# A change to a kernel

A Trainium2 kernel in Tile. Each change is traced through the code before it is run; then its result is given, and at the end why.

## The inputs

From the reference program:

~~~python
D_MODEL = 1024
BATCH = 1
SEQ = 1024
DEPTH = 2
GRID_W = 64
CTX_LEN = 256
N_MIXERS = 2
N_Q_HEADS = 16
N_KV_HEADS = 4
HEAD_DIM = 128
ATTN_WIDTH = N_Q_HEADS * HEAD_DIM
KV_WIDTH = N_KV_HEADS * HEAD_DIM
ATTN_PROJ = 2 * ATTN_WIDTH + 2 * KV_WIDTH
WINDOW = 128
BLOCK = 128
ROPE_BASE = 10000.0
CONV_WIDTH = 2 * D_MODEL
CONV_PROJ = 3 * CONV_WIDTH
CONV_K = 31
EPS = 1e-6
kernel_name = "hybrid_swa_sink_conformer_prefix_dit"
_drawn_inputs = setup_inputs
def setup_inputs(seed: int = 0) -> dict:
    key = jax.random.key(seed)
    ks = jax.random.split(key, 20)
    n_attn = (DEPTH + N_MIXERS - 1) // N_MIXERS
    n_conv = DEPTH // N_MIXERS
    nrm = jax.random.normal
    f32 = jnp.float32
    return {
        "x": nrm(ks[0], (BATCH, SEQ, D_MODEL), f32),
        "c": nrm(ks[1], (BATCH, D_MODEL), f32),
        "ctx": nrm(ks[2], (BATCH, CTX_LEN, D_MODEL), f32),
        "c_ctx": nrm(ks[3], (D_MODEL,), f32),
        "ada_w": nrm(ks[4], (DEPTH, D_MODEL, 3 * D_MODEL), f32) * D_MODEL ** -0.5,
        "ada_b": nrm(ks[5], (DEPTH, 3 * D_MODEL), f32) * 0.01,
        "norm_g": 1.0 + 0.01 * nrm(ks[6], (DEPTH, D_MODEL), f32),
        "attn_w_in": nrm(ks[7], (n_attn, D_MODEL, ATTN_PROJ), f32) * D_MODEL ** -0.5,
        "attn_sink": nrm(ks[8], (n_attn, N_Q_HEADS), f32) * 0.5,
        "attn_w_out": nrm(ks[9], (n_attn, ATTN_WIDTH, D_MODEL), f32) * ATTN_WIDTH ** -0.5,
        "conv_w_in": nrm(ks[10], (n_conv, D_MODEL, CONV_PROJ), f32) * D_MODEL ** -0.5,
        "conv_b_in": nrm(ks[11], (n_conv, CONV_PROJ), f32) * 0.01,
        "conv_dw_w": nrm(ks[12], (n_conv, CONV_K, CONV_WIDTH), f32) * CONV_K ** -0.5,
        "conv_dw_b": nrm(ks[13], (n_conv, CONV_WIDTH), f32) * 0.01,
        "conv_ln_g": 1.0 + 0.01 * nrm(ks[14], (n_conv, CONV_WIDTH), f32),
        "conv_ln_b": nrm(ks[15], (n_conv, CONV_WIDTH), f32) * 0.01,
        "conv_w_out": nrm(ks[16], (n_conv, CONV_WIDTH, D_MODEL), f32) * CONV_WIDTH ** -0.5,
        "final_g": 1.0 + 0.01 * nrm(ks[17], (D_MODEL,), f32),
    }
def setup_inputs(seed=0):
    import zlib
    import numpy as np
    out = dict(_drawn_inputs(seed))
    spreads = {}
    factors = {'ada_b': 5.506,
     'norm_g': 8.0,
     'attn_sink': 8.0,
     'conv_b_in': 54.106,
     'conv_dw_b': 64.0,
     'conv_ln_g': 64.0,
     'conv_ln_b': 64.0,
     'final_g': 31.974}
    for name, (base, spread) in spreads.items():
        noise = np.random.default_rng([zlib.crc32(name.encode()), seed]).standard_normal(out[name].shape)
        drawn = base * np.exp(spread * noise) if base else spread * noise
        out[name] = __import__('jax').numpy.asarray(drawn.astype(out[name].dtype))
    for name, factor in factors.items():
        out[name] = (out[name] * factor).astype(out[name].dtype)
    return out
~~~

## The kernel

This version passes the check below. Parts that the changes do not touch are left out, as marked.

~~~python
from contextlib import ExitStack
from collections import deque
import numpy as np
import concourse.bass as bass
import concourse.tile as tile
from concourse import mybir
from concourse._compat import with_exitstack
F32 = mybir.dt.float32
F32R = mybir.dt.float32r
AF = mybir.ActivationFunctionType
ALU = mybir.AluOpType
P = 128
D = 1024
T = 1024
CT = 256
KT = D // P
NH = 16
NG = 4
HD = 128
AW = NH * HD
KW = NG * HD
CW = 2 * D
NJ = CW // P
TAPS = 31
EPS = 1e-6
SCALE = HD ** -0.5
NEG = -1.0e30
TB = T // P
ADA_FP = ((0, 0), (0, 1), (0, 2), (0, 3), (1, 0), (1, 1), (2, 0), (2, 1))
ADA_G = ()
FILL = (12, 15, 11, 12)
DEFER = 6
EARLY = 2
FIRST = 5
EARLY_ROWS = 7
EARLY_FROM = 1
KEEP = 8
BYBLOCK = 3
ZV = (1, 4, 7)
P_COST = 1.5
D_COST = 0.75
JSPLIT = 15
ZFROM = 8
EA = 2
LOWS = 5
LATE_FROM = 7
LN_AT = (1, 6, 7)
LN1_AT = ((0, 2), (1, 0), (1, 1))
class Pages:
    def __init__(self, pool, n, tag, words):
        self.pool, self.tag, self.words = pool, tag, words
        self.free_ = deque(range(n))
        self.at = {}
        self.count = 0
    def alloc(self, dt, shape=None, name="pg"):
        if not self.free_:
            raise RuntimeError(str([t[1].name for t in self.at.values()]))
        i = self.free_.popleft()
        self.count += 1
        t = self.pool.tile([P] + list(shape or [self.words]), dt, tag=f"{self.tag}{i}",
                           name=f"{name}_{self.tag}_{self.count}", bufs=1)
        self.at[id(t)] = (i, t)
        return t
    def free(self, *ts):
        for t in ts:
            i, _ = self.at.pop(id(t))
            self.free_.append(i)
class InOrder:
    def __init__(self, tc, eng):
        self.tc, self.eng, self.on = tc, eng, False
    def __getattr__(self, name):
        f = getattr(self.eng, name)
        def call(*a, **k):
            r = f(*a, **k)
            return self.tc.keep_in_program_order(r) if self.on else r
        return call
@with_exitstack
def backbone_kernel(
    ctx_stack: ExitStack,
    tc: tile.TileContext,
    x, c, ctx, c_ctx, ada_w, ada_b, norm_g, attn_w_in, attn_sink, attn_w_out,
    conv_w_in, conv_b_in, conv_dw_w, conv_dw_b, conv_ln_g, conv_ln_b, conv_w_out, final_g,
    k_cos, k_sin, k_mask, k_ident, k_sel,
    out,
):
    nc = tc.nc
    V, A, G, PE, SY = (InOrder(tc, e) for e in (nc.vector, nc.scalar, nc.gpsimd, nc.tensor, nc.sync))
    def pin(which):
        for k, e in zip("VAGPS", (V, A, G, PE, SY)):
            e.on = k in which
    PSUM = bass.MemoryType.PSUM
    cpool = ctx_stack.enter_context(tc.tile_pool(name="cpool", bufs=1))
    pgpool = ctx_stack.enter_context(tc.tile_pool(name="pages", bufs=1))
    ps = ctx_stack.enter_context(tc.tile_pool(name="ps", bufs=2, space=PSUM))
    dr = ctx_stack.enter_context(tc.tile_pool(name="dr", bufs=1, space=bass.MemoryType.DRAM))
    pg = Pages(pgpool, 45, "page", 1024)
    hp = Pages(pgpool, 6, "half", 528)
    uid = [0]
    def nm(s):
        uid[0] += 1
        return f"{s}_{uid[0]}"
    def ps_s():
        return ps.tile([P, 1024], F32, tag="s", name=nm("pss"), bufs=2)
    oflip = [0]
    def ps_o(i=None):
        if i is None:
            oflip[0] ^= 1
            i = oflip[0]
        return ps.tile([P, 512], F32, tag=f"o{i}", name=nm("pso"), bufs=1)
    def ps_g():
        return ps.tile([P, 512], F32, tag="g", name=nm("psg"), bufs=2)
    flip = [0]
    def ps_og():
        flip[0] ^= 1
        return ps_o() if flip[0] else ps_g()
    def ctile(shape, dt, name):
        return cpool.tile(shape, dt, tag=name, name=name, bufs=1)
    def small(shape, dt=F32, name="sm", bufs=2):
        return cpool.tile(shape, dt, tag=f"{name}", name=nm(name), bufs=bufs)
    def act(out, in_, func, **kw):
        return A.activation(out=out, in_=in_, func=func, **kw)
    def tt(eng, out, a, b, op):
        return eng.tensor_tensor(out=out, in0=a, in1=b, op=op)
    def stt(out, in0, scalar, in1, op0, op1):
        return V.scalar_tensor_tensor(out=out, in0=in0, scalar=scalar, in1=in1, op0=op0, op1=op1)
    def split_lo(eng, lo, full, hi):
        return tt(eng, lo, full, hi.bitcast(F32), ALU.subtract)
    ident = ctile([P, P], F32, "ident")
# ... lines 129 to 138 left out
    SY.dma_start(out=crow[0:8], in_=c.rearrange("o (r p) -> (o r) p", p=P))
    SY.dma_start(out=crow[8:16], in_=c_ctx.rearrange("(r p) -> r p", p=P))
# ... lines 141 to 143 left out
    G.memset(ones, 1.0)
    def rstd_of(ssum, n, width, between=lambda: None):
        ms = small([P, width], name=f"ms{width}")
        V.tensor_scalar(out=ms, in0=ssum, scalar1=1.0 / n, scalar2=EPS, op0=ALU.mult, op1=ALU.add)
# ... lines 148 to 154 left out
        tt(V, q, q, ms, ALU.mult)
        V.tensor_scalar(out=q, in0=q, scalar1=-0.5, scalar2=1.5, op0=ALU.mult, op1=ALU.add)
        r2 = small([P, width], name=f"r2{width}")
        tt(V, r2, r, q, ALU.mult)
        return r2
    def mm3(o, wh, wl, rh, rl, start, stop):
        PE.matmul(o, wh, rh, start=start, stop=False)
        PE.matmul(o, wh, rl, start=False, stop=False)
        PE.matmul(o, wl, rh, start=False, stop=stop)
    behind = []
    class WStream:
        def __init__(self, srcs, nraw=2, lo_eng=None, hp=False):
            self.hp = hp
            self.srcs = srcs
            self.raw, self.hl = {}, {}
            self.nl = self.ns = 0
            self.nraw = nraw
            self.lo_eng = lo_eng or (lambda i: V)
        def load(self):
            if self.nl >= len(self.srcs) or self.nl - self.ns >= self.nraw:
                return
            i = self.nl
            r = pg.alloc(F32, [KT, P], "wraw")
            SY.dma_start(out=r, in_=self.srcs[i].rearrange("(k p) n -> p k n", p=P))
            self.raw[i] = r
            self.nl += 1
        def split(self, low=None):
            if self.ns >= self.nl:
                return
            i = self.ns
            r = self.raw.pop(i)
            h, l = pg.alloc(F32R, [KT, P], "whi"), pg.alloc(F32R, [KT, P], "wlo")
            if self.hp:
                with tc.high_priority():
                    act(h, r, AF.Copy)
                    split_lo(self.lo_eng(i), l, r, h)
            else:
                ins = act(h, r, AF.Copy)
                if behind:
                    after(ins, anchor_exp)
                    after(split_lo(self.lo_eng(i), l, r, h), anchor_rec)
                elif low is not None:
                    low.append(lambda: (split_lo(self.lo_eng(i), l, r, h), pg.free(r)))
                else:
                    split_lo(self.lo_eng(i), l, r, h)
            if low is None or behind:
                pg.free(r)
            self.hl[i] = (h, l)
            self.ns += 1
        def need(self, i):
            while self.ns <= i:
                self.load()
                self.split()
            return self.hl[i]
        def done(self, i):
            pg.free(*self.hl.pop(i))
    W = attn_w_in[0]
    def wcol(c0):
        return W[:, c0:c0 + P]
    wk = [wcol(AW + g * P) for g in range(NG)]
    wv = [wcol(AW + KW + g * P) for g in range(NG)]
    chunks = []
    cidx = {}
    def add_chunk(key, src):
        cidx[key] = len(chunks)
        chunks.append(src)
    for key, src in (("k", 0), wk[0]), (("q", 0), wcol(0)), (("v", 0), wv[0]):
        add_chunk(key, src)
    for h in range(NH):
        zq = [(("z", h), wcol(AW + 2 * KW + h * P))]
        if h + 1 < NH:
            zq.insert(1 if h < 4 or h % 4 == 3 else 0, (("q", h + 1), wcol((h + 1) * P)))
        for key, src in zq:
            add_chunk(key, src)
        if h % 4 == 3 and h + 1 < NH:
            add_chunk(("k", h // 4 + 1), wk[h // 4 + 1])
            add_chunk(("v", h // 4 + 1), wv[h // 4 + 1])
    wsA = WStream(chunks, nraw=4, lo_eng=lambda i: V if i else G)
    NPR = KT // 2
    R = {}
    araw = {}
    def ada_load(pr, pages=range(4)):
        if pr not in R:
            R[pr] = hp.alloc(F32, None, "arow")
            araw[pr] = [pg.alloc(F32, [2, 2, 256], "araw") for _ in range(4)]
        for i in pages:
            for j in range(2):
                SY.dma_start(out=araw[pr][i][:, :, j],
                             in_=ada_w[0, i * 256:i * 256 + 256, j * D + pr * 256:j * D + pr * 256 + 256]
                             .rearrange("(k p) n -> p k n", p=P))
        for j in range(2 if 3 in pages else 0):
            SY.dma_start(out=R[pr][4:5, j * 256:j * 256 + 256], in_=ada_b[0:1, j * D + pr * 256:j * D + pr * 256 + 256])
    def load_rows(src, n):
        ts = [pg.alloc(F32, [1024], "x") for _ in range(n)]
        for i in range(n):
            SY.dma_start(out=ts[i], in_=src[i * P:(i + 1) * P, :])
        return ts
# ... lines 252 to 271 left out
    def idle(n):
        o = gb
        for _ in range(n):
            PE.matmul(o, zr[:, 0:P], zr, start=True, stop=True)
# ... lines 276 to 292 left out
    def sumsq(tok, acc):
        junk = pg.alloc(F32, [1024], "junk")
        act(junk, tok, AF.Square, accum_out=acc)
        pg.free(junk)
    squares = {}
    def square(ts, which):
        n = len(ts)
        if id(ts) not in squares:
            squares[id(ts)] = small([P, n], name=f"ssx{n}", bufs=2)
        for i in which:
            sumsq(ts[i], squares[id(ts)][:, i:i + 1])
    def normalise(ts, engs, between=lambda: None):
        r = rstd_of(squares.pop(id(ts)), D, len(ts), between)
        for i in range(len(ts)):
            if engs[i] is A:
                act(ts[i], ts[i], AF.Copy, scale=r[:, i:i + 1])
            else:
                engs[i].tensor_scalar(out=ts[i], in0=ts[i], scalar1=r[:, i:i + 1], scalar2=1.0, op0=ALU.mult, op1=ALU.mult)
# ... lines 311 to 315 left out
    V.tensor_copy(cf[:, :, 0:2], csv)
    def modulated(psrc, dsts, s, b, n, lo_eng):
        f = pg.alloc(F32, [1024], "hf")
        V.tensor_scalar(out=f[:, 0:n], in0=psrc, scalar1=s, scalar2=b, op0=ALU.mult, op1=ALU.add)
        for dh, dl, view in dsts:
            act(dh, view(f), AF.Copy)
            split_lo(lo_eng, dl, view(f), dh)
        pg.free(f)
    def ada_split(pr, pages=range(4)):
        for i in pages:
            if (pr, i) not in ADA_FP:
                eng = G if (pr, i) in ADA_G else V
                raw = araw[pr][i]
                rv = raw.rearrange("p a b c -> p a (b c)")
                h, l = pg.alloc(F32R, [2, 512], "ahi"), pg.alloc(F32R, [2, 512], "alo")
                act(h, rv, AF.Copy)
                split_lo(eng, l, rv, h)
                pg.free(raw)
                araw[pr][i] = (h, l)
    ada_o, ada_n = {}, {}
    def ada_mm(pr, pages=range(4)):
        if pr not in ada_o:
            ada_o[pr], ada_n[pr] = ps_o(0), 0
# ... lines 339 to 353 left out
    def ada_cols(pr, bank=1):
        rw, m = R.pop(pr), mods[pr]
        cps = ps_o(bank)
        for i in range(4):
            PE.matmul(cps[:, 2 * i:2 * i + 2], rw[0:5, i * P:(i + 1) * P], sel[0:5], start=True, stop=True)
        hp.free(rw)
        with tc.high_priority():
            V.tensor_copy(m[:, 0:2], cps[:, 0:4].rearrange("p (a b) -> p a b", b=2))
            for i in range(2):
                V.tensor_scalar(out=m[:, 2 + i], in0=cps[:, 4 + 2 * i:6 + 2 * i], scalar1=1.0,
                                scalar2=vt[:, 96 + 2 * pr + i:97 + 2 * pr + i], op0=ALU.add, op1=ALU.mult)
    def turn(ts, kt, bank):
        tp = bank()
        for i in range(len(ts)):
            PE.transpose(tp[:, i * P:(i + 1) * P], ts[i][:, kt * P:(kt + 1) * P], ident)
        return tp
    def x_tiles(*todo):
        fs = []
        for tp, kt, half, eng in todo:
# ... lines 373 to 380 left out
        for f, (tp, kt, half, eng) in zip(fs, todo):
# ... lines 382 to 384 left out
    def x_tile(tp, kt, half, eng):
        if half == 0:
            Hh.append(pg.alloc(F32R, [1024], "hh"))
            Hl.append(pg.alloc(F32R, [1024], "hl"))
        sl = slice(half * 512, half * 512 + 512)
        m, i = mods[kt // 2], kt % 2
        with tc.high_priority():
            modulated(tp, [(Hh[kt][:, sl], Hl[kt][:, sl], lambda f: f[:, 0:512])], m[:, 2 + i, 0:1], m[:, i, 0:1], 512, eng)
# ... lines 393 to 408 left out
    def x_mm(kt, half, acc, which):
        sl = slice(half * 512, half * 512 + 512)
        for n in which:
            w = wsA.hl[n]
            mm3(acc[n], w[0][:, kt], w[1][:, kt], Hh[kt][:, sl], Hl[kt][:, sl], kt == 0, kt == KT - 1)
    def rope_start(o, sl, pool=hp, q=A):
        qe, qs, m = (pool.alloc(F32, None, "rope") for _ in range(3))
        e, w, r = qe[:, 0:512], qs[:, 0:512], m[:, 0:512]
        act(e, o, AF.Copy)
        q.dma_start(out=w[0:64], in_=e[64:128])
        q.dma_start(out=w[64:128], in_=e[0:64])
        tt(V, r, o, cos[:, sl], ALU.mult)
        return pool, (qe, qs, m), w, r
    def rope_end(started, sl, dh, dl, eng, rest=G):
        pool, pgs, w, r = started
        tt(rest, w, w, sin[:, sl], ALU.mult)
        tt(eng, r, r, w, ALU.add)
        act(dh, r, AF.Copy)
        split_lo(rest, dl, r, dh)
        pool.free(*pgs)
    def rope(o, sl, dh, dl, eng):
        rope_end(rope_start(o, sl), sl, dh, dl, eng)
    acc0 = [sa[:, 0:512], sa[:, 512:1024], ga]
# ... lines 432 to 434 left out
    low = []
# ... lines 436 to 493 left out
    SY.dma_start(out=cos, in_=k_cos)
    SY.dma_start(out=sin, in_=k_sin)
# ... lines 496 to 521 left out
    lo, hi = slice(0, 512), slice(512, 1024)
# ... lines 523 to 526 left out
    def vt_split(vf, n, dh, dl):
        tp = ps_o()
        for i in range(n // P):
            PE.transpose(tp[:, i * P:(i + 1) * P], vf[:, i * P:(i + 1) * P], ident)
        t3 = tp[:, 0:n].rearrange("p (a b) -> p a b", b=P)
        act(dh, t3, AF.Copy)
        split_lo(V, dl, t3, dh)
# ... lines 534 to 537 left out
    V.tensor_scalar(out=nsink, in0=sink, scalar1=-1.0, scalar2=None, op0=ALU.mult)
    ozd = dr.tile([NH, P, T], F32, tag="ozd", name="ozd")
    vpgs = []
    def load_vecs():
        vecs_pg = hp.alloc(F32, None, "vecs")
        vecs = vecs_pg[:, 0:P]
        SY.dma_start(out=vecs[0:48], in_=conv_b_in.rearrange("o (r p) -> (o r) p", p=P))
        SY.dma_start(out=vecs[48:64], in_=conv_dw_b.rearrange("o (r p) -> (o r) p", p=P))
        SY.dma_start(out=vecs[64:80], in_=conv_ln_g.rearrange("o (r p) -> (o r) p", p=P))
        SY.dma_start(out=vecs[80:96], in_=conv_ln_b.rearrange("o (r p) -> (o r) p", p=P))
        ab_pg = hp.alloc(F32, None, "adab")
        abrow = ab_pg[:, 0:P]
        SY.dma_start(out=abrow[0:8], in_=ada_b[0:1, 2048:3072].rearrange("o (r p) -> (o r) p", p=P))
        SY.dma_start(out=abrow[8:32], in_=ada_b[1:2, :].rearrange("o (r p) -> (o r) p", p=P))
        vpgs[:] = [vecs_pg, ab_pg]
    def turn_vecs():
        vecs, abrow = (t[:, 0:P] for t in vpgs)
        tp = ps_o()
        PE.transpose(tp[:, 0:96], vecs[0:96], ident[0:96, 0:96])
        V.tensor_copy(vt[:, 0:96], tp[:, 0:96])
        tp = ps_o()
        PE.transpose(tp[:, 0:32], abrow[0:32], ident[0:32, 0:32])
        V.tensor_copy(abt, tp[:, 0:32])
        hp.free(*vpgs)
    abt = ctile([P, 32], F32, "abt")
    gd = [dr.tile([1, D], F32, tag=f"gd{i}", name=f"gd{i}") for i in range(2)]
    mod1 = ctile([P, 16], F32, "mod1")
    acc_a = mask_pg[:, 768:1024]
    ada_raw = [cpool.tile([P, n], F32, tag=t, name=t + "_raw", bufs=1)[:, 0:256]
               for t, n in (("dww", NJ * TAPS), ("wsum", NJ * 16))]
    anchor = []
    anchor_scale = []
    anchor_exp, anchor_rec = [], []
    def after(ins, anchor=anchor):
        if anchor:
            tc.add_manual_dep(ins.ins, anchor[0].ins.name, mybir.DependencyInfo(
                mybir.DependencyClass.NoSync, mybir.DependencyReason.DATA), reason="behind the softmax")
    def ada_rest():
        todo = [(l, c0) for l, c0 in [(0, 2048 + 256 * i) for i in range(4)] + [(1, 256 * i) for i in range(12)]]
        todo = [(l, c0, kt) for l, c0 in todo for kt in range(KT)]
        def load(i):
            l, c0, kt = todo[i]
            SY.dma_start(out=ada_raw[i % 2], in_=ada_w[l, kt * P:(kt + 1) * P, c0:c0 + 256])
        load(0)
        for i, (l, c0, kt) in enumerate(todo):
# ... lines 583 to 600 left out
            if c0 >= 2048:
                PE.matmul(o[0:1, 0:256], ones[:, 0:1], acc_a, start=True, stop=True)
                V.tensor_copy(acc_a[0:1], o[0:1, 0:256])
                SY.dma_start(out=gd[l][:, c0 - 2048:c0 - 1792], in_=acc_a[0:1])
            else:
                for b in range(2):
                    PE.matmul(o[:, b:b + 1], acc_a[:, b * P:b * P + P], ones[:, 0:1], start=True, stop=True)
                V.tensor_copy(mod1[:, c0 // P:c0 // P + 2], o[:, 0:2])
    adag = ada_rest()
    Wo = attn_w_out[0]
    Wp = conv_w_out[0]
    NK = NJ // 2
    wolA, wolC = (dr.tile([2, NK, P, 2, 512], F32, tag=n, name=n) for n in ("wolA", "wolC"))
    def pair_rows(ap, m, kk):
        return ap[kk * 256:kk * 256 + 256, m * 512:m * 512 + 512].rearrange("(a p) n -> p a n", p=P)
    def low_parts():
        items = [(pair_rows(w, m, kk), d[m, kk]) for w, d in ((Wo, wolA), (Wp, wolC)) for m in range(2) for kk in range(NK)]
        for src, dst in items:
            raw = pg.alloc(F32, [2, 512], "low")
            SY.dma_start(out=raw, in_=src)
            yield "open"
            for b in range(2):
                hi = hp.alloc(F32R, None, "lhi")
                after(act(hi[:, 0:512], raw[:, b], AF.Copy), anchor_exp)
                after(split_lo(G, raw[:, b], raw[:, b], hi[:, 0:512]), anchor_scale)
                hp.free(hi)
                if b == 0:
                    yield "open"
            SY.dma_start(out=dst, in_=raw)
            pg.free(raw)
            yield "shut"
    subs = [(h, m) for h in range(2) for m in range(2)]
    seqB = [(s, kk) for s in range(len(subs)) for kk in range(NK)]
    later = deque()
    def proj_attn():
        st, oz = {}, {}
        todo = {"load": 0, "split": 0}
        def load(i):
            s, kk = seqB[i]
            h, m = subs[s]
            w, wl = pg.alloc(F32, [2, 512], "wo"), pg.alloc(F32R, [2, 512], "wol")
            SY.dma_start(out=w, in_=pair_rows(Wo, m, kk))
            SY.dma_start(out=wl.bitcast(F32), in_=wolA[m, kk])
            st[i] = [w, wl]
            if m == 0:
                f = pg.alloc(F32, [2, 512], "ozf")
                SY.dma_start(out=f, in_=ozd[2 * kk:2 * kk + 2, :, h * 512:h * 512 + 512].rearrange("a p n -> p a n"))
                oz[(h, kk)] = f
        def split(i):
            s, kk = seqB[i]
            h, m = subs[s]
            w, wl = st[i]
            wh = pg.alloc(F32R, [2, 512], "woh")
            act(wh, w, AF.Copy)
            pg.free(w)
            st[i] = (wh, wl)
            if m == 0:
                f = oz[(h, kk)]
                oh, ol = pg.alloc(F32R, [2, 512], "ozh"), pg.alloc(F32R, [2, 512], "ozl")
                act(oh, f, AF.Copy)
                split_lo(V, ol, f, oh)
                pg.free(f)
                oz[(h, kk)] = (oh, ol)
        def ahead(i, nl, ns):
            while todo["load"] <= min(i + nl, len(seqB) - 1):
                load(todo["load"])
                todo["load"] += 1
            while todo["split"] <= min(i + ns, len(seqB) - 1):
                split(todo["split"])
                todo["split"] += 1
        def block(s, kk, b, acc, w, o):
            for e in range(2):
                lh, ll = (t[:, e, b * P:b * P + P] for t in o)
                for a, c in ((lh, w[0]), (lh, w[1]), (ll, w[0])):
                    PE.matmul(acc, a, c[:, e], start=kk == 0 and e == 0 and a is lh and c is w[0],
                              stop=kk == NK - 1 and e == 1 and a is ll)
                    yield
        for i in range(EA):
            ahead(i, 0, -1)
            yield
        ahead(0, 1, 0)
        yield
        banks = {4: ps_g(), 5: ps_g()}
# ... lines 684 to 691 left out
        held = []
        xr = None
        for i, (s, kk) in enumerate(seqB):
# ... lines 695 to 740 left out
        SY.dma_start(out=x1d[rows, ns], in_=t)
        junk = hp.alloc(F32, None, "junk")
# ... lines 743 to 774 left out
    x1d = dr.tile([T, D], F32, tag="x1d", name="x1d")
# ... lines 776 to 778 left out
    def early_proj():
        pg.free(*Hh, *Hl, cos, sin)
        for v in projA:
            if v == "early":
                break
            yield
# ... lines 785 to 787 left out
    def gemm_half(wc, half, o):
        wh, wl = wc
        sl = slice(half * 512, half * 512 + 512)
        for kt in range(KT):
            PE.matmul(o, wh[:, kt], Hh[kt][:, sl], start=kt == 0, stop=False)
            yield
            PE.matmul(o, wh[:, kt], Hl[kt][:, sl], start=False, stop=False)
            yield
            PE.matmul(o, wl[:, kt], Hh[kt][:, sl], start=False, stop=kt == KT - 1)
            yield
# ... lines 798 to 815 left out
        def tail():
            if half == 2:
                vt_split(f, CT, *(c[:, i].rearrange("p (a b) -> p a b", b=P) for i in (2, 3)))
            else:
                vt_split(f, 512, *(t[:, half * 4:half * 4 + 4] for t in d))
            hp.free(f)
        return tail
    def target(kind, n):
        if kind == "q":
            qt[n] = d = (pg.alloc(F32R, [1024], "qh"), pg.alloc(F32R, [1024], "ql"))
        elif kind == "k":
            kvt[n] = [pg.alloc(F32R, [1024], "kh"), pg.alloc(F32R, [1024], "kl"), pg.alloc(F32R, [4, CT], "kvc")]
            d = kvt[n][0:2]
        elif kind == "v":
            kvt[n] += [pg.alloc(F32R, [TB, P], "vh"), pg.alloc(F32R, [TB, P], "vl")]
            d = kvt[n][3:5]
        else:
            zt[n] = d = pg.alloc(F32, [1024], "zs")
        return d
    def gemm_ctx(wc, o):
        for kt in range(KT):
            h, l = (t[:, kt % 4] for t in Hc[kt // 4])
            for a, b in ((0, h), (0, l), (1, h)):
                PE.matmul(o[:, 0:CT], wc[a][:, kt], b, start=kt == 0 and a == 0 and b is h, stop=kt == KT - 1 and a == 1)
                yield
    PARTS = {"q": (0, 1), "z": (0, 1), "k": (0, 1, 2), "v": (2, 0, 1)}
    def job(key):
        kind, n = key
        i = cidx[key]
        wc = wsA.need(i)
        d = target(kind, n)
        wsA.load()
        late = None
        for half in PARTS[kind]:
            o = ps_g()
            gh = gemm_ctx(wc, o) if half == 2 else gemm_half(wc, half, o)
            for m, _ in enumerate(gh):
                yield
                if m == DEFER - 1 and late:
                    late()
            if half == PARTS[kind][0] and wsA.ns <= i + 1:
                wsA.split()
                wsA.load()
            late = finish(kind, n, half, o, d)
            ready.add((kind, n, half))
        if late:
            vlate[n] = late
        wsA.done(i)
        if key == ("v", NG - 1):
            for t in Hc:
                pg.free(*t)
    def run(gen):
        for _ in gen:
            pass
    fillq = deque()
    finished = set()
    def fill(n, until=None):
        while n > 0 and fillq and until not in finished:
            try:
                next(fillq[0][1])
                n -= 1
            except StopIteration:
                finished.add(fillq.popleft()[0])
    ready = set()
    def enqueue(key):
        fillq.append((key, job(key)))
    ptile = {}
    def scores(h, qb):
        g = h // 4
        q = qt[h]
        kk = kvt[g]
        c = kk[2]
        k0, k1 = max(qb - 1, 0), min(qb + 1, TB - 1)
        nw = (k1 - k0 + 1) * P
        s = ps_s()
        w0 = 512 - nw
        qsl = slice(qb * P, qb * P + P)
        ksl = slice(k0 * P, k0 * P + nw)
        for n, (a, b) in enumerate(((0, 0), (0, 1), (1, 0))):
            PE.matmul(s[:, w0:512], q[a][:, qsl], kk[b][:, ksl], start=n == 0, stop=n == 2)
            PE.matmul(s[:, 512:768], q[a][:, qsl], c[:, b], start=n == 0, stop=n == 2)
        p = pg.alloc(F32, [1024], "p")
        sc8 = small([P, 3], name="sc", bufs=6)
        nmx, l0, ri = (sc8[:, i:i + 1] for i in range(3))
        w = nw + CT
        G.tensor_copy(p[:, w:w + 1], nsink[:, h:h + 1])
        sc = dict(scale=-SCALE, scalar=nsink[:, h:h + 1], op0=ALU.add, op1=ALU.min, accum_out=nmx)
        if qb == TB - 1:
            ttr = V.tensor_tensor_reduce(
                out=p[:, 0:w].rearrange("p (a b) -> p a b", a=2),
                in0=s[:, w0:768].rearrange("p (a b) -> p a b", a=2),
                in1=mask.rearrange("p (a b) -> p a b", a=2)[:, :, 0:256],
                **sc)
        else:
            ttr = V.tensor_tensor_reduce(out=p[:, 0:w], in0=s[:, w0:768], in1=mask[:, 640 - w:640], **sc)
        anchor_exp[:] = [act(p[:, 0:w + 1], p[:, 0:w + 1], AF.Exp, bias=nmx, scale=-1.0, accum_out=l0)]
        anchor_rec[:] = [V.reciprocal(ri, l0)]
        anchor_scale[:] = [G.tensor_scalar(out=p[:, 0:w], in0=p[:, 0:w], scalar1=ri, scalar2=1.0, op0=ALU.mult, op1=ALU.mult)]
        ptile[(h, qb)] = p
    def transposes(h, qb):
        p = ptile.pop((h, qb))
        k0, k1 = max(qb - 1, 0), min(qb + 1, TB - 1)
        nb = k1 - k0 + 1
        tb = ps_s()
        ql = qb % 4
        rels = []
        for kb in range(k1, k0 - 1, -1):
            rel = 1 - (kb - qb)
            rels.append(rel)
            PE.transpose(tb[:, rel * P:(rel + 1) * P], p[:, (kb - k0) * P:(kb - k0 + 1) * P], ident)
        for i in range(2):
            PE.transpose(tb[:, (3 + i) * P:(4 + i) * P], p[:, (nb + i) * P:(nb + i + 1) * P], ident)
        pg.free(p)
        tv = tb[:, 0:640].rearrange("p (a b) -> p a b", b=P)
        for r0, r1 in (((0, 2), (3, 5)) if qb == 0 else ((1, 5),) if qb == TB - 1 else ((0, 5),)):
            b0 = 1 + ql + 4 * r0
            bs = slice(b0, b0 + 4 * (r1 - r0 - 1) + 1, 4)
            act(pthi[:, bs], tv[:, r0:r1], AF.Copy)
            anchor[:] = [split_lo(V, ptlo[:, bs], tv[:, r0:r1], pthi[:, bs])]
    def pv(h, half):
        g = h // 4
        while ("z", h, half) not in ready:
            fill(1)
        c, vh, vl = kvt[g][2:5]
        o = ps_o()
        q0 = half * 4
        work = [(*(c[:, n, i * P:i * P + P] for n in (2, 3)), slice(13 + 4 * i, 17 + 4 * i), slice(0, 512)) for i in range(2)]
        for kb in range(max(q0 - 1, 0), min(q0 + 4, TB - 1) + 1):
            qa, qz = max(kb - 1, q0), min(kb + 1, q0 + 3)
            b0 = 1 + 4 * (1 - (kb - qa)) + (qa - q0)
            n = qz - qa + 1
            if n == 1 and kb > qa:
                work.append((vh[:, kb], vl[:, kb], slice(0, 5, 4), slice(256, 512)))
            elif n == 1:
                work.append((vh[:, kb], vl[:, kb], slice(9, 22, 12), slice(0, 256)))
            else:
                work.append((vh[:, kb], vl[:, kb], slice(b0, b0 + 5 * (n - 1) + 1, 5),
                             slice((qa - q0) * P, (qz - q0 + 1) * P)))
        for n, (a, b, ps_, os_) in enumerate(work):
            last = n == len(work) - 1
            PE.matmul(o[:, os_], a, pthi[:, ps_], start=n == 0, stop=False)
            PE.matmul(o[:, os_], a, ptlo[:, ps_], start=False, stop=False)
            PE.matmul(o[:, os_], b, pthi[:, ps_], start=False, stop=last)
        sl = slice(half * 512, half * 512 + 512)
        oz = hp.alloc(F32, None, "oz")
        stt(oz[:, 0:512], o, 0.5, zt[h][:, sl], ALU.mult, ALU.mult)
        SY.dma_start(out=ozd[h, :, sl], in_=oz[:, 0:512])
        hp.free(oz)
        if half:
            pg.free(zt.pop(h))
            pg.free(*qt.pop(h))
# ... lines 967 to 971 left out
    o = ps_o(0)
    run(gemm_ctx(wsA.hl[0], o))
    rope_end(rk0, lo, *(t[:, lo] for t in d0[0]), V, V)
    tails.append(finish("v", 0, 1, acc1[2], d0[2]))
    rope_end(rq0, lo, *(t[:, lo] for t in d0[1]), V, V)
    rq1 = rope_start(acc1[1], hi, pg, SY)
    finish("k", 0, 2, o, d0[0])
    rk1 = rope_start(acc1[0], hi, hp, SY)
    o = ps_o(1)
    run(gemm_ctx(wsA.hl[2], o))
    tails.append(finish("v", 0, 2, o, d0[2]))
    rope_end(rq1, hi, *(t[:, hi] for t in d0[1]), V, V)
    rope_end(rk1, hi, *(t[:, hi] for t in d0[0]), V, V)
    for i in range(3):
        wsA.done(i)
    wsA.nraw = 2
    wsA.load()
    load_vecs()
    fill(6)
    tails[0]()
    fill(3)
    scores(0, 0)
    tails[1]()
    fill(3)
    tails[2]()
    fill(3)
    scores(0, 1)
    fill(4)
    steps = [(h, qb) for h in range(NH) for qb in range(TB)]
    lows = low_parts()
    lstate = ["shut"]
    pvq = deque()
    for _ in range(2):
        next(adag)
    for i, (h, qb) in enumerate(steps):
        if i == 3:
            turn_vecs()
            behind.append(1)
        if qb == 0:
            for n in (() if h % 4 == 3 else (h + 1,) if h % 4 or not h else (h, h + 1)):
                for key in ((("z", n), ("q", n + 1)) if n < 4 or n % 4 == 3 else (("q", n + 1), ("z", n))):
                    if key[1] < NH:
                        enqueue(key)
        if (h, qb) == (NH - 1, EARLY_FROM):
            run(lows)
            for _ in range(EA + 1):
                next(projA)
            fillq.append((("wo", 0), early_proj()))
        if lstate[0] == "open" or h and (h % 4 < 3 or qb < LOWS):
            lstate[0] = next(lows, "shut")
        nxt = steps[i + 1] if i + 1 < len(steps) else None
        regroup = nxt and nxt[1] == 0 and nxt[0] % 4 == 0
        ahead = steps[i + 2] if i + 2 < len(steps) else None
        if ahead and ahead[1] == 0:
            fill(1000, ("q", h + 1))
        if ahead and ahead[0] // 4 == h // 4:
            scores(*ahead)
        if not regroup:
            fill(FILL[0 if h < 4 else 1 if h % 4 == 0 else 2 if h < 12 else 3])
        if pvq:
            pv(*pvq.popleft())
        if regroup:
            g = nxt[0] // 4
            old = kvt[g - 1]
            run(job(("k", g)))
            transposes(h, qb)
            run(job(("v", g)))
            pv(h, 1)
            pg.free(*old)
            scores(*nxt)
            vlate.pop(g)()
            scores(*ahead)
            continue
        transposes(h, qb)
        if qb % 4 == 3:
            pvq.append((h, qb // 4))
        for _ in range(2 if qb == 1 or qb == 6 and h % 2 else 1):
            next(adag, None)
    while pvq:
        fill(12)
        pv(*pvq.popleft())
    behind.clear()
    fill(1000)
    pg.free(*kvt[NG - 1])
    pg.free(mask_pg)
    def gate_rows(i):
        t = pg.alloc(F32, [1024], "gate")
        SY.dma_start(out=t, in_=gd[i].partition_broadcast(P).rearrange("p o d -> p (o d)"))
        return t
    for _ in adag:
# ... lines 1062 to 1067 left out
        SY.dma_start(out=dwr[i][0:TAPS, :], in_=conv_dw_w[0, :, i * 1024:(i + 1) * 1024])
    def turn_taps(q):
        o = ps_o()
        for i in range(4):
            j = q * 4 + i
            PE.transpose(o[:, i * 32:(i + 1) * 32], dwr[j // 8][0:32, (j % 8) * P:(j % 8 + 1) * P], ident[0:32, 0:32])
        V.tensor_copy(dww[:, q * 4:q * 4 + 4, :], o[:, 0:128].rearrange("p (a b) -> p a b", b=32)[:, :, 0:TAPS])
        if q == 3:
            pg.free(*dwr)
            sum_taps()
    for q in range(4):
        later.append(lambda q=q: turn_taps(q))
# ... lines 1080 to 1091 left out
    zsd = dr.tile([NJ, P, T], F32, tag="zsd", name="zsd")
    ubuf, usbuf = [], []
    for t in ("pthi", "ptlo"):
        f = cpool.tile([P, 5, 528], F32, tag=t, name=nm("ubuf"), bufs=1)
# ... lines 1096 to 1101 left out
    def sum_taps():
        V.tensor_copy(wsum[:, :, 0:1], dww[:, :, 0:1])
        tt(V, wsum[:, :, 1:16], dww[:, :, 2:31:2], dww[:, :, 1:30:2], ALU.add)
    dwb2 = ctile([P, NJ], F32, "dwb2")
    V.tensor_scalar(out=dwb2, in0=vt[:, 48:64], scalar1=2.0, scalar2=None, op0=ALU.mult)
# ... lines 1107 to 1111 left out
    def v2(ap):
        return ap.rearrange("p (a b) -> p a b", b=256)
    def conv_dve(j, n0, n1):
# ... lines 1115 to 1127 left out
        def chain(ins):
            nonlocal last
            if last is not None:
                tc.add_manual_dep(ins.ins, last.ins.name, mybir.DependencyInfo(
                    mybir.DependencyClass.NoSync, mybir.DependencyReason.DATA), reason="interleave")
            last = ins
# ... lines 1134 to 1188 left out
    def conv_unit(j, n0, n1, whole=None):
        if (j, n0) not in conv:
            st = {"done": False, "us": None, "n0": n0, "n1": whole or n1}
            conv[(j, n0)] = st
            if whole and whole > n1:
                conv[(j, n1)] = st
            pq.append(conv_pool(j, n0, whole or n1))
        opened.add((j, n0))
        dq.append(conv_dve(j, n0, n1))
    rot = [0]
    budget = {"d": 0.0, "p": 0.0}
    def pump(q, key, dt, cost):
        budget[key] = min(budget[key] + dt, 30.0)
        while q and budget[key] >= cost:
            try:
                next(q[0])
                budget[key] -= cost
            except StopIteration:
                q.popleft()
    def advance(dt):
        pump(pq, "p", dt, P_COST)
        pump(dq, "d", dt, D_COST)
    def vh(j, half):
        return vpg[j][:, :, half * 256:half * 256 + 256]
# ... lines 1213 to 1260 left out
    def late_seq():
        yield from layer_norm(0)
        for j in range(JSPLIT, NJ):
            conv_unit(j, 256, 512)
        while dq or pq:
            advance(2.6)
            yield 2.6
        yield from layer_norm(1)
# ... lines 1269 to 1271 left out
        for _ in range(opened_gates):
# ... lines 1273 to 1294 left out
        wh, wl = wsB.need(i)
# ... lines 1296 to 1336 left out
        def __missing__(self, key):
            return sigp[:, key[1]]
    sigt = SigHalves()
    pending = []
    def late_step():
        if pending:
            pending.clear()
            ln_run(5.2, len(late) in LN_AT)
            late.append(1)
    def late_now():
        if ("a", NJ - 1) not in border[:cur[0]]:
            return
        late0.append(1)
        if len(late0) == LATE_FROM:
            while dq or pq:
                advance(2.6)
            late.append(1)
        if late:
            pending.append(1)
    wst, gst, x2 = {}, {}, {}
    def tok_rows(ap, h, b):
        n0 = h * 256 + b % 2 * P
        return ap.rearrange("(n a) d -> a n d", a=2)[b // 2, n0:n0 + P]
    def w_load(i):
        s, kk = seqB[i]
        m = subs[s][1]
        w, wl = pg.alloc(F32, [2, 512], "wo"), pg.alloc(F32R, [2, 512], "wol")
        SY.dma_start(out=w, in_=pair_rows(Wp, m, kk))
        SY.dma_start(out=wl.bitcast(F32), in_=wolC[m, kk])
        wst[i] = [w, wl]
    def w_split(i):
        w, wl = wst[i]
        wh = pg.alloc(F32R, [2, 512], "woh")
        act(wh, w, AF.Copy)
        pg.free(w)
        wst[i] = (wh, wl)
    def g_split(s, k):
        h, m = subs[s]
        if (h, k) not in gst:
            t = pg.alloc(F32R, [2, 2, 256], "gs")
            act(t[:, 0], vh(k, h), AF.Copy)
            split_lo(V, t[:, 1], vh(k, h), t[:, 0])
            gst[(h, k)] = t
            vdone(k, h)
    def vdone(k, h):
        if h:
            pg.free(vpg.pop(k))
# ... lines 1384 to 1398 left out
        junk = hp.alloc(F32, None, "junk")
        act(junk[:, 0:n], t[:, cs], AF.Square, accum_out=ss[:, m + part:m + part + 1])
        hp.free(junk)
    def weigh(m, b, eng, c0=0, n=512):
        t = x2[(m, b // 2)][:, b % 2, c0:c0 + n]
        tt(eng, t, t, fg[:, m * 512 + c0:m * 512 + c0 + n], ALU.mult)
    def root(ss, i):
        act(ss[:, 4:5], ss[:, i:i + 1], AF.Sqrt)
    def refine(ss, i):
        V.reciprocal(ss[:, 5:6], ss[:, 4:5])
        stt(ss[:, 6:7], ss[:, 5:6], ss[:, i:i + 1], ss[:, 5:6], ALU.mult, ALU.mult)
        stt(ss[:, 7:8], ss[:, 6:7], -3.0, ss[:, 5:6], ALU.add, ALU.mult)
    def scaled(s, b, m, eng, q):
        t, r = x2[(m, b // 2)], x2[b][:, 7:8]
        if eng is A:
            act(t[:, b % 2], t[:, b % 2], AF.Copy, scale=r)
        else:
            V.tensor_scalar(out=t[:, b % 2], in0=t[:, b % 2], scalar1=r, scalar2=None, op0=ALU.mult)
        q.dma_start(out=tok_rows(out[0], subs[s][0], b)[:, m * 512:m * 512 + 512], in_=t[:, b % 2])
        if b % 2:
            used.append(t)
# ... lines 1420 to 1456 left out
    def bgB(s, kk):
        ln_run(14.0, (s, kk) in LN1_AT)
    def proj_out():
        todo = {"load": 0, "split": 0, "g": 0}
        def ahead(i, nl, ns, ng):
            while todo["load"] <= min(i + nl, len(seqB) - 1):
                w_load(todo["load"])
                todo["load"] += 1
            while todo["split"] <= min(i + ns, len(seqB) - 1):
                w_split(todo["split"])
                todo["split"] += 1
            while todo["g"] <= min(i + ng, len(seqB) - 1):
                s, kk = seqB[todo["g"]]
                for e in range(2):
                    g_split(s, 2 * kk + e)
                todo["g"] += 1
# ... lines 1473 to 1478 left out
        held = []
        for i, (s, kk) in enumerate(seqB):
# ... lines 1481 to 1488 left out
            gh = [gst[(h, 2 * kk + e)] for e in range(2)]
            def block(b, part=None, kk=kk, wh=wh, wl=wl, gh=gh, acc=acc):
                if isinstance(acc[b], list) and part is None:
                    for part in range(2):
# ... lines 1493 to 1509 left out
                            def mm(b, part=None):
                                for f in held:
                                    f(b, part)
# ... lines 1513 to 1534 left out
    def bgA(s, kk):
        if s == 2 and kk == 6:
            wsB.load()
            wsB.load()
        if s == 3 and kk >= 5:
            wsB.split()
        for _ in range(2 if kk >= 2 else 0):
            if later:
                later.popleft()()
# ... lines 1544 to 1574 left out
    SY.dma_start(out=fg, in_=final_g.partition_broadcast(P))
    V.tensor_scalar(out=fg, in0=fg, scalar1=-0.5, scalar2=None, op0=ALU.mult)
    while len([1 for j, h in yready if h == 0]) < NJ:
# ... lines 1578 to 1582 left out
    grid_w, base, half = 64, 10000.0, HD // 2
# ... lines 1584 to 1600 left out
_INS = ["x", "c", "ctx", "c_ctx", "ada_w", "ada_b", "norm_g", "attn_w_in", "attn_sink", "attn_w_out",
        "conv_w_in", "conv_b_in", "conv_dw_w", "conv_dw_b", "conv_ln_g", "conv_ln_b", "conv_w_out", "final_g"]
_OUTS = [((1, T, D), "float32")]
def kernel(**inputs):
# ... lines 1605 to 1609 left out
    for name, a in named:
        arrays[f"in_{name}_dram"] = np.ascontiguousarray(a)
        args.append(nc.dram_tensor(f"in_{name}_dram", a.shape, mybir.dt.from_np(a.dtype), kind="ExternalInput").ap())
    for i, (shape, dtype) in enumerate(_OUTS):
        dt = mybir.dt.from_np(np.dtype(dtype))
        args.append(nc.dram_tensor(f"out_{i}_dram", shape, dt, kind="ExternalOutput").ap())
# ... lines 1616 to 1620 left out
~~~

## The check

Each version is built for the chip and then run in the instruction-level simulator with its race detector on. The run must end, and the outputs must be finite and agree with the reference within bounds. A version can fail by a data race, a semaphore race, a deadlock, NaN or inf, wrong values, a read of memory that it has not written, or a refusal by the build. The simulator fills memory that was never written with NaN and refuses most reads of bytes that still belong to an earlier tile. Tile gives a tile its slot at its first write; tiles of one tag take their slots in the order in which the code first writes them, while other ready work may be reordered; a deadlock over slots is found when the kernel is built.

## Change 1, to the kernel above

~~~diff
--- before.py
+++ after.py
@@ -26,6 +26,7 @@
 SCALE = HD ** -0.5
 NEG = -1.0e30
 TB = T // P
+BRIEF = ("araw", "x", "junk", "hf", "rope", "arow")
 ADA_FP = ((0, 0), (0, 1), (0, 2), (0, 3), (1, 0), (1, 1), (2, 0), (2, 1))
 ADA_G = ()
 FILL = (12, 15, 11, 12)
@@ -47,24 +48,33 @@
 LN_AT = (1, 6, 7)
 LN1_AT = ((0, 2), (1, 0), (1, 1))
 class Pages:
-    def __init__(self, pool, n, tag, words):
-        self.pool, self.tag, self.words = pool, tag, words
-        self.free_ = deque(range(n))
+    def __init__(self, tag, words):
+        self.tag, self.words = tag, words
+        self.free_ = deque()
+        self.first = deque()
         self.at = {}
         self.count = 0
+    def add(self, pool, n, tag, first=False):
+        slots = [(pool, f"{tag}{i}", first) for i in range(n)]
+        (self.first if first else self.free_).extend(slots)
+        return slots
+    def drop(self, slots):
+        for slot in slots:
+            (self.first if slot[2] else self.free_).remove(slot)
     def alloc(self, dt, shape=None, name="pg"):
-        if not self.free_:
+        own = self.first if name in BRIEF and self.first else self.free_ or self.first
+        if not own:
             raise RuntimeError(str([t[1].name for t in self.at.values()]))
-        i = self.free_.popleft()
+        slot = own.popleft()
         self.count += 1
-        t = self.pool.tile([P] + list(shape or [self.words]), dt, tag=f"{self.tag}{i}",
-                           name=f"{name}_{self.tag}_{self.count}", bufs=1)
-        self.at[id(t)] = (i, t)
+        t = slot[0].tile([P] + list(shape or [self.words]), dt, tag=slot[1],
+                         name=f"{name}_{self.tag}_{self.count}", bufs=1)
+        self.at[id(t)] = (slot, t)
         return t
     def free(self, *ts):
         for t in ts:
-            i, _ = self.at.pop(id(t))
-            self.free_.append(i)
+            slot, _ = self.at.pop(id(t))
+            (self.first if slot[2] else self.free_).append(slot)
 class InOrder:
     def __init__(self, tc, eng):
         self.tc, self.eng, self.on = tc, eng, False
@@ -93,8 +103,20 @@
     pgpool = ctx_stack.enter_context(tc.tile_pool(name="pages", bufs=1))
     ps = ctx_stack.enter_context(tc.tile_pool(name="ps", bufs=2, space=PSUM))
     dr = ctx_stack.enter_context(tc.tile_pool(name="dr", bufs=1, space=bass.MemoryType.DRAM))
-    pg = Pages(pgpool, 45, "page", 1024)
-    hp = Pages(pgpool, 6, "half", 528)
+    pg, hp, pp = Pages("page", 1024), Pages("half", 528), Pages("prob", 642)
+    pg.add(pgpool, 42, "page")
+    hp.add(pgpool, 6, "half")
+    stage = [None, []]
+    def swap(name, *kinds):
+        if stage[0] is not None:
+            for pages, slots in stage[1]:
+                pages.drop(slots)
+            stage[0].close()
+        stage[0] = ExitStack()
+        pool = stage[0].enter_context(tc.tile_pool(name=name, bufs=1, reuse_waits="tile"))
+        stage[1] = [(pages, pages.add(pool, n, f"{name}{k}", first)) for k, (pages, n, first) in enumerate(kinds)]
+        ctx_stack.callback(lambda s=stage[0]: s.close())
+    swap("front", (pg, 3, True))
     uid = [0]
     def nm(s):
         uid[0] += 1
@@ -161,7 +183,7 @@
         PE.matmul(o, wh, rh, start=start, stop=False)
         PE.matmul(o, wh, rl, start=False, stop=False)
         PE.matmul(o, wl, rh, start=False, stop=stop)
-    behind = []
+    behind, put_off = [], deque()
     class WStream:
         def __init__(self, srcs, nraw=2, lo_eng=None, hp=False):
             self.hp = hp
@@ -182,6 +204,8 @@
             if self.ns >= self.nl:
                 return
             i = self.ns
+            while put_off:
+                put_off.popleft()()
             r = self.raw.pop(i)
             h, l = pg.alloc(F32R, [KT, P], "whi"), pg.alloc(F32R, [KT, P], "wlo")
             if self.hp:
@@ -192,12 +216,12 @@
                 ins = act(h, r, AF.Copy)
                 if behind:
                     after(ins, anchor_exp)
-                    after(split_lo(self.lo_eng(i), l, r, h), anchor_rec)
+                    put_off.append(lambda: (after(split_lo(self.lo_eng(i), l, r, h)), pg.free(r)))
                 elif low is not None:
                     low.append(lambda: (split_lo(self.lo_eng(i), l, r, h), pg.free(r)))
                 else:
                     split_lo(self.lo_eng(i), l, r, h)
-            if low is None or behind:
+            if low is None and not behind:
                 pg.free(r)
             self.hl[i] = (h, l)
             self.ns += 1
@@ -614,21 +638,23 @@
     def pair_rows(ap, m, kk):
         return ap[kk * 256:kk * 256 + 256, m * 512:m * 512 + 512].rearrange("(a p) n -> p a n", p=P)
     def low_parts():
-        items = [(pair_rows(w, m, kk), d[m, kk]) for w, d in ((Wo, wolA), (Wp, wolC)) for m in range(2) for kk in range(NK)]
-        for src, dst in items:
-            raw = pg.alloc(F32, [2, 512], "low")
-            SY.dma_start(out=raw, in_=src)
-            yield "open"
-            for b in range(2):
+        items = [(w[kk * 256 + e * P:kk * 256 + e * P + P, m * 512:m * 512 + 512], d[m, kk, :, e])
+                 for w, d in ((Wo, wolA), (Wp, wolC)) for m in range(2) for kk in range(NK) for e in range(2)]
+        got, held = deque(), []
+        for i in range(len(items) + 2):
+            if i >= 2:
+                raw, dst = got.popleft()
                 hi = hp.alloc(F32R, None, "lhi")
-                after(act(hi[:, 0:512], raw[:, b], AF.Copy), anchor_exp)
-                after(split_lo(G, raw[:, b], raw[:, b], hi[:, 0:512]), anchor_scale)
-                hp.free(hi)
-                if b == 0:
-                    yield "open"
-            SY.dma_start(out=dst, in_=raw)
-            pg.free(raw)
-            yield "shut"
+                after(act(hi[:, 0:512], raw, AF.Copy), anchor_exp)
+                after(split_lo(G, raw, raw, hi[:, 0:512]), anchor_scale)
+                SY.dma_start(out=dst, in_=raw)
+                hp.free(hi, held.pop(0))
+            if i < len(items):
+                held.append(hp.alloc(F32, None, "low"))
+                raw = held[-1][:, 0:512]
+                SY.dma_start(out=raw, in_=items[i][0])
+                got.append((raw, items[i][1]))
+            yield
     subs = [(h, m) for h in range(2) for m in range(2)]
     seqB = [(s, kk) for s in range(len(subs)) for kk in range(NK)]
     later = deque()
@@ -651,14 +677,19 @@
             h, m = subs[s]
             w, wl = st[i]
             wh = pg.alloc(F32R, [2, 512], "woh")
-            act(wh, w, AF.Copy)
+            ins = act(wh, w, AF.Copy)
+            if behind:
+                after(ins, anchor_exp)
             pg.free(w)
             st[i] = (wh, wl)
             if m == 0:
                 f = oz[(h, kk)]
                 oh, ol = pg.alloc(F32R, [2, 512], "ozh"), pg.alloc(F32R, [2, 512], "ozl")
-                act(oh, f, AF.Copy)
-                split_lo(V, ol, f, oh)
+                ins = act(oh, f, AF.Copy)
+                low = split_lo(V, ol, f, oh)
+                if behind:
+                    after(ins, anchor_exp)
+                    after(low)
                 pg.free(f)
                 oz[(h, kk)] = (oh, ol)
         def ahead(i, nl, ns):
@@ -894,7 +925,7 @@
         for n, (a, b) in enumerate(((0, 0), (0, 1), (1, 0))):
             PE.matmul(s[:, w0:512], q[a][:, qsl], kk[b][:, ksl], start=n == 0, stop=n == 2)
             PE.matmul(s[:, 512:768], q[a][:, qsl], c[:, b], start=n == 0, stop=n == 2)
-        p = pg.alloc(F32, [1024], "p")
+        p = pp.alloc(F32, None, "p")
         sc8 = small([P, 3], name="sc", bufs=6)
         nmx, l0, ri = (sc8[:, i:i + 1] for i in range(3))
         w = nw + CT
@@ -925,13 +956,15 @@
             PE.transpose(tb[:, rel * P:(rel + 1) * P], p[:, (kb - k0) * P:(kb - k0 + 1) * P], ident)
         for i in range(2):
             PE.transpose(tb[:, (3 + i) * P:(4 + i) * P], p[:, (nb + i) * P:(nb + i + 1) * P], ident)
-        pg.free(p)
+        pp.free(p)
         tv = tb[:, 0:640].rearrange("p (a b) -> p a b", b=P)
         for r0, r1 in (((0, 2), (3, 5)) if qb == 0 else ((1, 5),) if qb == TB - 1 else ((0, 5),)):
             b0 = 1 + ql + 4 * r0
             bs = slice(b0, b0 + 4 * (r1 - r0 - 1) + 1, 4)
             act(pthi[:, bs], tv[:, r0:r1], AF.Copy)
             anchor[:] = [split_lo(V, ptlo[:, bs], tv[:, r0:r1], pthi[:, bs])]
+        while put_off:
+            put_off.popleft()()
     def pv(h, half):
         g = h // 4
         while ("z", h, half) not in ready:
@@ -990,6 +1023,7 @@
     fill(6)
     tails[0]()
     fill(3)
+    swap("prob", (pp, 3, False), (hp, 2, False))
     scores(0, 0)
     tails[1]()
     fill(3)
@@ -999,7 +1033,6 @@
     fill(4)
     steps = [(h, qb) for h in range(NH) for qb in range(TB)]
     lows = low_parts()
-    lstate = ["shut"]
     pvq = deque()
     for _ in range(2):
         next(adag)
@@ -1017,8 +1050,8 @@
             for _ in range(EA + 1):
                 next(projA)
             fillq.append((("wo", 0), early_proj()))
-        if lstate[0] == "open" or h and (h % 4 < 3 or qb < LOWS):
-            lstate[0] = next(lows, "shut")
+        if h and (h % 4 < 3 or qb < LOWS) and i % 3:
+            next(lows, None)
         nxt = steps[i + 1] if i + 1 < len(steps) else None
         regroup = nxt and nxt[1] == 0 and nxt[0] % 4 == 0
         ahead = steps[i + 2] if i + 2 < len(steps) else None
@@ -1033,20 +1066,27 @@
         if regroup:
             g = nxt[0] // 4
             old = kvt[g - 1]
+            pg.free(*old[0:2])
             run(job(("k", g)))
             transposes(h, qb)
-            run(job(("v", g)))
+            new = job(("v", g))
+            for _ in range(22):
+                next(new)
             pv(h, 1)
-            pg.free(*old)
+            pg.free(*old[2:])
+            run(new)
             scores(*nxt)
+            scores(*ahead)
             vlate.pop(g)()
-            scores(*ahead)
             continue
         transposes(h, qb)
         if qb % 4 == 3:
             pvq.append((h, qb // 4))
-        for _ in range(2 if qb == 1 or qb == 6 and h % 2 else 1):
+        for _ in range(2 if qb == 1 or qb == 6 and h % 2 or qb in (4, 6) and 4 <= h < 12 else 1):
             next(adag, None)
+    swap("back", (pg, 3, False))
+    while put_off:
+        put_off.popleft()()
     while pvq:
         fill(12)
         pv(*pvq.popleft())
~~~

### Trace

1. Hunks in order.
 - `BRIEF` names six brief page kinds.
 - `Pages` now holds (pool, tag, first) slots, with `add` and `drop`.
 - Pools: 42 "page" and 6 "half" stay fixed. `swap` opens "front" (3 pages), later "prob" (3 of 642 words plus 2 of 528), later "back" (3 pages).
 - `put_off` queue: `WStream.split` with `behind` set defers the low half and the freeing of `r`. The next `split`, the end of `transposes`, and the loop's end drain it.
 - `low_parts` works on [P, 512] parts in `hp` pages.
 - `proj_attn.split` gains anchors.
 - `scores` takes `p` from `pp`; `transposes` frees it there.
 - The `lows` cadence loses `lstate`.
 - Regroup: K pages are freed first, the V job is advanced 22 yields, then `pv`, freeing, the rest of the job, both `scores`, and `vlate`.
 - `adag` gets extra trips; `swap("back")` and a drain follow the loop.

2. Space of the swapped regions. "front" is 3 × 4096 = 12288 bytes. "prob" is 3 × 2568 = 7704 plus 2 × 2112 = 4224, so 11928, and rounding each tile up to 32 bytes gives 3 × 2592 + 4224 = 12000. "back" is 12288. With the 42 fixed pages the peak equals the former 45 pages. No growth.

3. Is a `p` tile of 642 words wide enough? The largest `w` is 384 + 256 = 640 at qb 1 to 6, and `p[:, w:w + 1]` touches word 640. At qb 0 and 7, w = 512. `transposes` reads at most (nb + 2) × 128 = 640 words. It fits. At most three are live: (h,qb), (h,qb+1) and (h,qb+2), since `scores(*ahead)` precedes `transposes`. In the regroup step `transposes(h, qb)` frees one before `scores(*nxt)` and `scores(*ahead)`, leaving two live. Three slots suffice.

4. Can `drop` find its slots free? "front" slots need all brief tenants gone. The fallback `self.free_ or self.first` could lodge a long tenant there only if the 42 ran out. The lines deciding that count include left-out setup code, so it remains open. At "back", every `p` has been transposed and `run(lows)` at (15, 1) has emptied `held`.

5. `low_parts`: 64 items, 66 trips. Trip 0 takes "low" a and loads; trip 1 takes b; trip 2 takes `hi`, converts a, stores it, frees `hi` and a, then takes c. Trips 64 and 65 only drain. `raw` is in SBUF, so the GpSimd subtract is legal. `d[m, kk, :, e]` is [P, 512], matching the [2, NK, P, 2, 512] layout. The later reader `wolA[m, kk]` sees both e halves because `run(lows)` precedes the `projA` start. Nothing wrong there.

6. Is freeing `old[0:2]` early safe? These are kh and kl. The last `scores` of the group, (3, 7), was emitted at step (3, 5), when `ahead` was (3, 7). `pv(3, 1)` reads `kvt[g][2:5]` only, and those are freed after it. The new K tile takes a page whose readers are already traced, so its slot waits on them.

7. The deferral: who writes `wl` before its first reader? Previously `split_lo(self.lo_eng(i), l, r, h)` was traced inside `split`. Now it is a lambda, while `self.hl[i] = (h, l)` is published immediately. `need(i)` has `while self.ns <= i`, so for a chunk already split it returns `hl[i]` without draining. Each consumer thus needs a `transposes` or another `split` between the chunk's split and its first `wl` matmul.

8. Ordinary middle trip, head 1. A job splits its successor after its first 24 matmuls, and the successor begins 24 yields later. With `fill(12)` per step, at least one `transposes` normally lies between. At (0, 6), the printed fills total 6+3+3+3+4 = 19 plus 6 × 12 = 72, so 91. If the left-out queueing is z0, q1, q1's mid split near 72 has already been drained. This case closes, subject to that unseen queueing.

9. Regroup at (3, 7), g = 1. Chunk order near it: z3, q4, k1, v1, then for h = 4 `zq.insert(... 0 ...)` since 4 is neither below 4 nor 3 mod 4, so q5, z4. Let v1 have index i.
 - q4's middle split left ns = i, with k1 split. q4 is complete by `fill(1000, ("q", 4))` at (3, 6), and `transposes(3, 6)` drains k1's low.
 - `run(job(("k", 1)))`: after half 0, ns = i ≤ i, so v1 is split and its low deferred. `transposes(3, 7)` drains it. v1's `wl` is therefore written before the 22 yields of `new`.
 - `new` runs 22 of `gemm_ctx`'s 24 matmuls, then `pv(3, 1)`, then `run(new)`. After part 2, which is `PARTS["v"][0]`, the test `wsA.ns <= i + 1` reads i + 1 ≤ i + 1, true. q5 was loaded by the K job's second `wsA.load()` (nl − ns within nraw = 2) if not before, so `split` goes ahead: it allocates `h` and `l` for q5, emits `act(h, r, AF.Copy)`, and appends q5's `split_lo` to `put_off`; ns = i + 2.

10. Does anything drain it before q5's job? The remainder of the V job makes no further split. Then come `scores(4, 0)`, `scores(4, 1)`, `vlate.pop(1)()` and `continue`, which skips the bottom `transposes`. `finish` is partly left out, but `put_off` is a new name and the complete diff adds no use of it there.
 Next step (4, 0): h % 4 == 0 and h nonzero gives n in (4, 5), and n = 4 queues q5 first. `fillq` was empty, as head 3 queued nothing and q4 was finished. `next(lows, None)` and `scores(4, 2)` do not drain. Then `fill(15)` (FILL[1]) runs `job(("q", 5))`: `need` returns at once, and `gemm_half` emits 15 matmuls, of which every third is `PE.matmul(o, wl[:, kt], Hh[kt][:, sl], ...)`, five reads of `wl` at kt 0 to 4.
 Only afterwards does `transposes(4, 0)` reach `put_off.popleft()()` and trace the write of `l`.

11. Could dependency tracking rescue this? A read traced before the write has no earlier writer to wait on; the later write becomes ordered after the read instead. The `l` tile gets its slot only at its first write, so those five reads meet bytes the tile never had: another tile's data or stale content. The same pattern recurs for q9 at (8, 0) and q13 at (12, 0).

12. Would an unaccumulated small error slip by instead? The tile's contents are not merely imprecise, because the tile has had no writer at all, and the simulator refuses such a read before any comparison.

13. Weighing. The `drop` question of step 4 rests on unseen counts and carries little weight. The unwritten `wl` of q5 at (4, 0) follows on every schedule from program order. The forecast is a read of memory not written for that tile; a refusal by the build at that same read is the lesser alternative.

Verdict before the run: it reads memory that it has not written, or goes out of bounds (chance of passing: 6 in 100).

### Result

The version read memory that it had not written, or went out of bounds.

~~~text
RuntimeError: Attempt to read data for sbuf tensor wlo_page_172_2745 (id: 362) accessed memory that's potentially conflicting with
  - wraw_page_157_2225 (line 70, id: 314)
~~~

## Trying a fix

Step 10 found this fault. The tile read is `wlo_page_172_2745` (id 362), likely q5's low half; `wraw_page_157_2225` (id 314) is the raw tile still owning its bytes. Draining `put_off` in `need` covers every regroup and every `job`.

~~~diff
--- before.py
+++ after.py
@@ -230,4 +230,6 @@
                 self.load()
                 self.split()
+            while put_off:
+                put_off.popleft()()
             return self.hl[i]
         def done(self, i):
~~~

Every job takes its pair from `need`, so each deferred `split_lo` is now traced before the first matmul on `wl`, at q5, q9 and q13 too. The raw page is freed no later than before, so no page count grows, though page order shifts. The anchor used is an earlier instruction, so no cycle is expected. A fault later in the run, in the regroup order or the part-wise `low_parts`, may have been hidden. Chance of passing: 87 in 100.

The patched version passed the check.

The run confirms that draining `put_off` in `need` removes the refused read; the patched version was not run on a chip. This cures the fault. It gives up some deferral, since a low half still queued when its job starts is now traced there, not after `transposes`. By the code, a drain before the regroup branch's `continue` would mend that path as well; it was not tried. That the tile was q5's is an inference. The other hunks passed together, so none is proven alone.

## Why change 1 failed

The deciding rule comes from the code and the check's stated terms: a tile must be written, in program order, before it is read. Before the change, once `behind` was set, `split` itself traced `split_lo` before `self.hl[i]` was published. Only the setup path through `low` deferred it.

A chip would be harmed too (not run): the code gives those matmuls no earlier writer to wait for, so they multiply leftover bytes as low weights.

The trace in hindsight. One detail is wrong. Step 9 says `transposes(3, 6)` drains k1's low. With 12 matmuls per step after `fill(1000, ("q", 3))` at (2, 6), q4's middle split falls no later than (3, 4), so an earlier `transposes` has drained it already. The conclusion of step 9 does not change. Steps 9 and 10 decided the case. Step 8 rested on left-out queueing, and its title says head 1 while its numbers are for head 0. Step 4 left open whether `drop` finds its slots free: the patched version makes the same swaps and passed, so that doubt is settled for the build. The failing run stopped at one read, so the recurrences at q9 and q13 were not shown; the same repair covers them. Step 10 inferred the unseen part of `finish` from the diff.

To carry over. When a write is moved into a deferred queue while its tile is handed out at once, list every drain point and walk each path from the split to the first read, including branches that end in `continue` and skip the usual drain.
